# A change to a kernel

A Trainium2 kernel in raw Bass. Each change is traced through the code before it is run; then its result is given, and at the end why.

## The inputs

From the reference program:

~~~python
D_MODEL = 1024
BATCH = 1
SEQ = 256
DEPTH = 2
GRID_W = 64
CTX_LEN = 256
HEAD_DIM = 64
ROPE_FREQS = HEAD_DIM // 4
ROPE_THETA = 10000.0
ATTN_SCALE = HEAD_DIM ** -0.5
NEG_INF = -1e30
Q_BLOCK = 128
WINDOW = 128
A_HEADS = 8
A_KV = 2
W_HEADS = 8
W_KV = 2
HY_WIDTH = 512
HY_SHORT = 3
HY_BANDS = 16
HY_EMB = 1 + 2 * HY_BANDS
HY_HIDDEN = 64
HY_TARGET = 1e-2
HY_FAST_DECAY = 0.3
HY_SLOW_DECAY = 1.5
N_BRANCH = 3
N_GROUPS = 4
EXPERTS_PER_GROUP = 4
N_EXPERTS = N_GROUPS * EXPERTS_PER_GROUP
TOP_K = 2
D_EXPERT = 512
N_MOD = 6
EPS = 1e-6
IN_SPLITS = (A_HEADS * HEAD_DIM, A_KV * HEAD_DIM, A_KV * HEAD_DIM, 3 * HY_WIDTH,
             W_HEADS * HEAD_DIM, W_KV * HEAD_DIM, W_KV * HEAD_DIM, N_BRANCH * D_MODEL)
IN_OFFSETS = tuple(int(o) for o in np.cumsum(IN_SPLITS)[:-1])
D_IN = int(sum(IN_SPLITS))
F32 = jnp.float32
kernel_name = 'hybrid_flow_trunk'
~~~

The reference program's inputs, by name, type and shape:

~~~text
x: float32 [1, 256, 1024]
c: float32 [1, 1024]
ctx: float32 [1, 256, 1024]
c_ctx: float32 [1024]
ada_w: float32 [2, 1024, 6144]
ada_b: float32 [2, 6144]
norm1_g: float32 [2, 1024]
norm2_g: float32 [2, 1024]
w_in: float32 [2, 1024, 6144]
qk_g: float32 [2, 4, 64]
hy_short_w: float32 [2, 3, 1536]
hy_short_b: float32 [2, 1536]
hy_f_w1: float32 [2, 33, 64]
hy_f_b1: float32 [2, 64]
hy_f_freq: float32 [2, 64]
hy_f_w2: float32 [2, 64, 64]
hy_f_b2: float32 [2, 64]
hy_f_w3: float32 [2, 64, 1024]
hy_bias: float32 [2, 512]
sinks: float32 [2, 8]
w_branch: float32 [2, 3, 512, 1024]
w_out: float32 [2, 1024, 1024]
router_g_w: float32 [2, 1024, 4]
router_g_b: float32 [2, 4]
router_e_w: float32 [2, 1024, 16]
router_e_b: float32 [2, 16]
exp_w1: float32 [2, 16, 1024, 512]
exp_w3: float32 [2, 16, 1024, 512]
exp_w2: float32 [2, 16, 512, 1024]
~~~

## The kernel

This version passes the check below. Parts that the changes do not touch are left out, as marked.

~~~python
from contextlib import ExitStack
import numpy as np
import concourse.bass as bass
from concourse import mybir
F32 = mybir.dt.float32
ALU = mybir.AluOpType
ACT = mybir.ActivationFunctionType
AX_X = mybir.AxisListType.X
P = 128
D = 1024
KD = D // P
SEQ = 256
LAYERS = 2
HD = 64
HEADS = 8
HW = 512
CH = HW // P
NEXP = 16
NGRP = 4
DE = 512
FE = DE // P
HID = 64
EMB = 33
SLOTS = 3
SLOT = KD * 512
TT = 4
# ... lines 27 to 31 left out
def chained(engine, own, count):
    def link(ins, sem=None, value=None):
        if sem is None:
            count[0] += 1
            sem, value = own, count[0]
        ins.then_inc(sem, 1)
        engine.wait_ge(sem, value)
    return link
def tiles_of(l):
    return TT if l < LAYERS - 1 else 2
# ... lines 42 to 46 left out
def attention_steps(l):
    units = attention_units(l)
    steps = []
    for i in range(len(units) + LAG_O + 2):
# ... lines 51 to 56 left out
        j = i - LAG_O - 2
        if 0 <= j < len(units) and units[j][2] == HEADS - 1:
# ... lines 59 to 90 stand in the diff
            add((l, "QA", t), ALLB)
        for t in range(TT):
# ... lines 93 to 103 left out
        for step in attention_steps(l):
# ... lines 105 to 126 left out
        for half in range(2):
# ... lines 128 to 131 left out
        for t in range(T):
            add((l, "LG", t), ALLB)
# ... lines 134 to 148 stand in the diff
        for j in range(12):
            out.append(((l, "ADA", j), None))
        for what in ("QA", "KV", "QW"):
# ... lines 152 to 158 left out
        for half in range(2):
# ... lines 160 to 162 left out
                out.append(((l, what, e), None))
    return out
# ... lines 165 to 172 stand in the diff
    for n, (key, _) in enumerate(loads):
        total[n % SLOTS] += 32 if key[1] == "KV" else 16
        loaded_at.append(total[n % SLOTS])
    with ExitStack() as stack:
        def sb(name, shape):
            return stack.enter_context(nc.sbuf_tensor(name, shape, F32))
        def sem(name):
            return stack.enter_context(nc.semaphore(name))
        ps = [stack.enter_context(nc.psum_tensor(f"bank{b}", [P, 512], F32)) for b in range(8)]
        X = sb("X", [P, TT, D])
        HT = sb("HT", [P, KD, TT * P])
        ring = sb("ring", [P, SLOTS, SLOT])
        R1 = sb("R1", [P, 12 * 512])
        R2 = sb("R2", [P, TT * D])
        R3 = sb("R3", [P, 9216])
        KSG = sb("KSG", [P, 5 * HW])
        YA = sb("YA", [P, 2, 512])
        TMP = sb("TMP", [P, 4, 512])
        ident = sb("ident", [P, P])
        ones = sb("ones", [P, P])
        DF = sb("DF", [P, 2, 6 * P])
# ... lines 194 to 206 left out
        FW = sb("FW", [HID, LAYERS, 2, HID])
        MOD = sb("MOD", [P, 48, 2])
# ... lines 209 to 212 left out
        ST = sb("ST", [P, 64])
        HS = sb("HS", [P, 2, 4, HEADS])
        AT = sb("AT", [P, 2, 5, HEADS])
# ... lines 216 to 227 stand in the diff
        DEC = R3[:, 0:2048].rearrange("p (t h n) -> p t h n", t=2, h=2)
        W3 = R3[0:HID, 2048:3072]
        FH = R3[:, 3072:5120].rearrange("p (t h n) -> p t h n", t=2, h=2)
        FAB = R3[:, 5120:7168].rearrange("p (t h n) -> p t h n", t=2, h=2)
        FN = R3[:, 7168:7680]
        Z = R3[0:EMB, 7680:7936]
        FT = R3[0:HID, 7936:9216].rearrange("p (a n) -> p a n", a=5)
# ... lines 235 to 237 left out
        V = R3[:, 5120:6144].rearrange("p (t a n) -> p t a n", t=TT, a=2)
        QN = R3[:, 6144:8192].rearrange("p (t n) -> p t n", t=4)
# ... lines 240 to 245 stand in the diff
        bank_free = [sem(f"bank_free{b}") for b in range(8)]
        slot_loaded = [sem(f"slot_loaded{s}") for s in range(SLOTS)]
# ... lines 248 to 250 left out
        filter_loaded = sem("filter_loaded")
        out_stored = sem("out_stored")
        dve_steps = sem("dve_steps")
# ... lines 254 to 258 left out
        filter_sin = sem("filter_sin")
# ... lines 260 to 262 left out
        filter_abs = sem("filter_abs")
        filter_ab = sem("filter_ab")
# ... lines 265 to 276 left out
        yh_ready = sem("yh_ready")
# ... lines 278 to 283 stand in the diff
        def wait_bank(eng, key, more=0):
            b, n = fill_at[key]
            if n:
                eng.wait_ge(bank_free[b], more + n)
        def wait_full(eng, key, more=0):
            b, n = fill_at[key]
            eng.wait_ge(bank_full[b], more + n + 1)
# ... lines 291 to 296 stand in the diff
            return load_no[key] % SLOTS
        def wait_slot(eng, key, more=0):
            n = load_no[key]
            eng.wait_ge(slot_loaded[n % SLOTS], more + loaded_at[n])
        def slot(key):
            return ring[:, slot_of(key), :]
        def slot_kn(key):
            return slot(key).rearrange("p (k n) -> p k n", k=KD)
# ... lines 305 to 330 left out
        def _(sp):
# ... lines 332 to 348 left out
            def expert_source(l, what, e):
                w = {"W1": exp_w1, "W3": exp_w3, "W2": exp_w2}[what]
                return w[l, e].rearrange("(k p) n -> p k n", p=P)
            def wait_free(l, n, more=None):
# ... lines 353 to 355 left out
                if key[1] == "ADA" and key[2] < 11:
                    sp.wait_ge(ada_read, 11 * key[0] + key[2] + 1)
                elif key[1] == "ADA":
                    wait_full(sp, (key[0], "MOD"))
                elif last is None:
                    raise AssertionError(key)
                else:
                    wait_full(sp, last)
            sp.dma_start(X[:, 0:2, :], x[0].rearrange("(t p) d -> p t d", p=P)).then_inc(x_loaded, 16)
# ... lines 365 to 385 stand in the diff
                        dst = slot(key).rearrange("p (k a n) -> p k a n", k=KD, a=2)
                        for a in range(2):
                            n0 = 512 + 2304 * a
                            src = w_in[l].rearrange("(k p) n -> p k n", p=P)[:, :, n0:n0 + 256]
                            sp.dma_start(dst[:, :, a, :], src).then_inc(slot_loaded[n % SLOTS], 16)
                        continue
# ... lines 392 to 397 stand in the diff
                    kk = FE if what == "W2" else KD
                    sp.dma_start(slot((l, what, 0)).rearrange("p (k n) -> p k n", k=kk), expert_source(l, what, 0)) \
                        .then_inc(slot_loaded[n % SLOTS], 16)
# ... lines 401 to 415 stand in the diff
            sp.wait_ge(out_stored, 32)
        @block.gpsimd
        def _(pool):
            link = chained(pool, pool_steps, [0])
            nc.gpsimd.memset(ones[:, :], 1.0).then_inc(ones_ready, 1)
# ... lines 421 to 442 left out
        def _(act):
            link = chained(act, act_steps, [0])
            def read(ins, key, more=0):
                b, n = fill_at[key]
                link(ins, bank_free[b], more + n + 1)
# ... lines 448 to 471 left out
            small += [
                (DF[:, :, :], k_dft.rearrange("(t p) n -> p t n", p=P)),
                (IF[:, :, :], k_idft.rearrange("(t p) n -> p t n", p=P)),
# ... lines 475 to 480 stand in the diff
                act.dma_start(dst, src).then_inc(params_loaded, 16)
            act.wait_ge(params_loaded, 16 * SMALL)
            link(nc.scalar.activation(CR[:, :], CR[:, :], ACT.Silu), cond_ready, 1)
            def norm_squares(l, norm):
                T = TT if not norm else tiles_of(l)
                for t in range(T):
# ... lines 487 to 492 left out
                    if norm and t == 0:
                        wait_full(act, (l, "BR", 2, KD - 1))
# ... lines 495 to 507 left out
            def copy_out(dst, key, src=None):
                wait_full(act, key)
                read(nc.scalar.copy(dst, bank(key)[:, :] if src is None else src), key)
# ... lines 511 to 514 left out
            for l in range(LAYERS):
                T = tiles_of(l)
                N = T * P
# ... lines 518 to 521 left out
                for t in range(2):
                    for half in range(2):
                        j = 4 * l + 2 * t + half
                        wait_read(act, (l, "F3", t, half))
# ... lines 526 to 549 left out
                for i, s in yat.items():
                    if s[0] == "S":
                        _, kind, t, h = s
# ... lines 553 to 557 left out
                        if u >= 3:
                            prev = [k for k, v in units.items() if v == u - 3][0]
                            wait_full(act, (prev[0], "PT", *prev[1:]))
# ... lines 561 to 565 left out
                    elif s[0] == "YAT":
                        _, kind, t = s
# ... lines 568 to 572 left out
                for j, b in enumerate((1, 0, 2)):
                    for ch in range(KD):
# ... lines 575 to 577 left out
                        if i >= 0:
                            wait_read(act, (l, "BR", (1, 0, 2)[i // KD], i % KD))
                        read(nc.scalar.activation(TMP[:, ch % 2, 0:N], bank(key)[:, 0:N], ACT.Sigmoid), key)
                norm_squares(l, 1)
# ... lines 582 to 596 stand in the diff
            link = chained(dve, dve_steps, steps)
            tt, ts, stt = nc.vector.tensor_tensor, nc.vector.tensor_scalar, nc.vector.scalar_tensor_tensor
            def read(ins, key, more=0):
                b, n = fill_at[key]
                link(ins, bank_free[b], more + n + 1)
# ... lines 602 to 681 left out
            dve.wait_ge(params_loaded, 16 * SMALL)
            link(ts(NSINK[:, :, :], SINK[:, :, :], -1.0, None, ALU.mult))
            for l in range(LAYERS):
# ... lines 685 to 688 left out
                if l == 0:
                    wait_full(dve, (l, "C"))
                    read(nc.vector.tensor_copy(CC[:, :], bank((l, "C"))[:, 0:16]), (l, "C"))
# ... lines 692 to 767 left out
                for s in attention_steps(l):
                    if s[0] == "S":
# ... lines 770 to 777 left out
                        if u >= 4:
                            prev = [k for k, v in units.items() if v == u - 4][0]
                            wait_read(dve, (prev[0], "S", *prev[1:]))
# ... lines 781 to 793 left out
                    elif s[0] == "O" and s[3] == HEADS - 1:
# ... lines 795 to 803 left out
                        if g >= 2:
                            prev = [k for k, v in groups.items() if v == g - 2][0]
                            wait_full(dve, (prev[0], "YAT", *prev[1:]))
# ... lines 807 to 848 left out
                for half in range(2):
                    cols = slice(512 * half, 512 * half + 512)
# ... lines 851 to 882 left out
                for e4 in range(4):
                    link(nc.vector.tensor_copy(RT[:, 6, 0:T, e4:NEXP:4], og))
                op(le, le, RT[:, 6, 0:T, :], ALU.mult)
# ... lines 886 to 898 stand in the diff
                link(nc.vector.tensor_reduce(sg_, RT[:, 1, 0:T, 0:4], AX_X, ALU.add))
# ... lines 900 to 902 left out
                op(r2, r1, RT[:, 1, 0:T, 4:5], ALU.mult)
# ... lines 904 to 931 stand in the diff
                    link(tt(X[:, t, :], X[:, t, :], FACC[:, t, :], ALU.add),
                                experts_done, (T0 if l else 0) + t + 1)
        @block.tensor
        def _(pe):
            mm = nc.tensor.matmul
            def product(key, dst, pairs):
                for i, (a, b) in enumerate(pairs):
                    ins = mm(dst, a, b, start=(i == 0), stop=(i == len(pairs) - 1))
                return ins
# ... lines 941 to 965 left out
            def query_transposes(l, what, src_what, t):
# ... lines 967 to 969 left out
                for h in range(4):
# ... lines 971 to 976 stand in the diff
                T = tiles_of(l)
                N = T * P
# ... lines 979 to 981 left out
                if l == 0:
                    key = (l, "C")
# ... lines 984 to 1020 stand in the diff
                    for q in range(4):
# ... lines 1022 to 1029 left out
                wait_read(pe, (l, "N1", KD - 1))
# ... lines 1031 to 1061 left out
                for s in attention_steps(l):
                    if s[0] == "S":
                        _, kind, t, h = s
# ... lines 1065 to 1071 left out
                    elif s[0] == "PT":
# ... lines 1073 to 1075 left out
                        wait_read(pe, (l, "S", kind, t, h))
# ... lines 1077 to 1130 left out
                for b in (1, 0, 2):
                    wait_slot(pe, (l, "BR", b))
                    wb = slot((l, "BR", b)).rearrange("p (k n) -> p k n", k=CH)
                    if b == 1:
                        pe.wait_ge(yh_ready, CH * seqs[(l, T // 2 - 1)] + CH)
# ... lines 1136 to 1151 left out
                pe.wait_ge(merged, KD * l + KD)
# ... lines 1153 to 1161 left out
                wait_read(pe, (l, "N2", KD - 1))
                for t in range(T):
                    key = (l, "LG", t)
                    wait_bank(pe, key)
# ... lines 1166 to 1196 stand in the diff
    f = np.arange(n)
    ang = 2 * np.pi * np.outer(t, f) / (2 * n)
# ... lines 1199 to 1221 left out
    s = np.stack([-np.sin(a), np.sin(a)], axis=2).reshape(n, HD)
    rope = np.stack([c, s], axis=1)
# ... lines 1224 to 1230 stand in the diff
        "router_g_w", "router_g_b", "router_e_w", "router_e_b", "exp_w1", "exp_w3", "exp_w2"]
def kernel(**inputs):
# ... lines 1233 to 1245 left out
~~~

## The check

Each version is built for the chip and then run in the instruction-level simulator with its race detector on. The run must end, and the outputs must be finite and agree with the reference within bounds. A version can fail by a data race, a semaphore race, a deadlock, NaN or inf, wrong values, a read of memory that it has not written, or a refusal by the build. The simulator fills memory that was never written with NaN and refuses most reads of bytes that still belong to an earlier tile.

## Change 1, to the kernel above

~~~diff
--- before.py
+++ after.py
@@ -59,32 +59,32 @@
             steps.append(("YAT", *units[j][:2]))
     return steps
 ALLB = tuple(range(8))
-MOE_H1, MOE_H3, MOE_Y = (0, 1), (2, 3), (4, 5, 6, 7)
+CAP = (112, 64)
+FILTER_BANKS = tuple(range(7))
+SC_BANKS = (7, 5, 6)
+OVER_AT = {(what, i): (2 * w + i % 2, i // 2) for w, what in enumerate(("H1", "H3")) for i in range(FE)}
 def plan_fills():
-    at, count, turn = {}, [0] * 8, {}
+    at, count, turn, per = {}, [0] * 8, {}, {}
     def add(key, banks):
         t = turn.get(banks, 0)
         turn[banks] = t + 1
         b = banks[t % len(banks)]
         at[key] = (b, count[b])
         count[b] += 1
-    def repeat(banks, more):
-        for b in banks:
-            count[b] += more
     for l in range(LAYERS):
         T = tiles_of(l)
         add((l, "PR"), ALLB)
         if l == 0:
             add((l, "C"), ALLB)
+        add((l, "MOD"), (7,))
         for k in ("F1", "F2"):
-            add((l, k), ALLB)
+            add((l, k), FILTER_BANKS)
         for t in range(2):
             for half in range(2):
-                add((l, "F3", t, half), ALLB)
-        add((l, "FN"), ALLB)
+                add((l, "F3", t, half), FILTER_BANKS)
+        add((l, "FN"), FILTER_BANKS)
         for m in range(5):
-            add((l, "FK", m), ALLB)
-        add((l, "MOD"), ALLB)
+            add((l, "FK", m), FILTER_BANKS)
         for k in range(KD):
             add((l, "N1", k), ALLB)
         for t in range(T):
@@ -134,15 +134,29 @@
         for s in range(T // 2):
             for half in range(2):
                 add((l, "GB", 1, s, half), ALLB)
-        for i in range(FE):
-            add((l, "H1", i), MOE_H1)
-            add((l, "H3", i), MOE_H3)
         for t in range(T):
             for half in range(2):
-                add((l, "Y", t, half), MOE_Y)
-        repeat(MOE_H1 + MOE_H3, (NEXP - 1) * FE // 2)
-        repeat(MOE_Y, (NEXP - 1) * T // 2)
-    return at
+                add((l, "TK", t, half), ALLB)
+        add((l, "RANK"), ALLB)
+        scatters = [(t, half) for t in range(T) for half in range(2)]
+        for half in range(2):
+            add((l, "GA0", half), (3 + half,))
+        before = list(count)
+        add((l, "ST"), (2,))
+        add((l, "H1"), (0,))
+        add((l, "H3"), (1,))
+        for i, (t, half) in enumerate(scatters):
+            add((l, "SC", t, half), SC_BANKS[i % 3:i % 3 + 1])
+        for half in range(2):
+            add((l, "GA", half), (3 + half,))
+        for half in range(2):
+            add((l, "Y", half), (5 + half,))
+        for b in range(8):
+            per[(l, b)] = count[b] - before[b]
+            count[b] += (NEXP - 1) * per[(l, b)]
+        for i, (t, half) in enumerate(scatters):
+            add((l, "SCL", t, half), SC_BANKS[i % 3:i % 3 + 1])
+    return at, per
 def weight_loads():
     out = []
     for l in range(LAYERS):
@@ -165,8 +179,8 @@
 def build(nc, x, c, ctx_in, c_ctx, ada_w, ada_b, norm1_g, norm2_g, w_in, qk_g, hy_short_w, hy_short_b, hy_f_w1,
           hy_f_b1, hy_f_freq, hy_f_w2, hy_f_b2, hy_f_w3, hy_bias, sinks, w_branch, w_out, router_g_w, router_g_b,
           router_e_w, router_e_b, exp_w1, exp_w3, exp_w2, k_ident, k_dft, k_idft, k_decay, k_z, k_rope, k_mask,
-          k_first, out):
-    fill_at = plan_fills()
+          k_first, k_tri, k_iota, out):
+    fill_at, fills_per_expert = plan_fills()
     loads = weight_loads()
     load_no = {key: n for n, (key, _) in enumerate(loads)}
     loaded_at, total = [], [0] * SLOTS
@@ -216,12 +230,19 @@
         NMX = sb("NMX", [P, 4])
         CMB = sb("CMB", [P, TT, NEXP])
         CE = sb("CE", [P, TT])
+        TRI = sb("TRI", [P, P])
+        IOTA = sb("IOTA", [P, P])
+        POS = sb("POS", [P, TT, NEXP + 1])
+        CMBX = sb("CMBX", [P, TT, NEXP + 1])
+        PCOL = sb("PCOL", [P, TT])
+        FLAG = stack.enter_context(nc.sbuf_tensor("FLAG", [P, 1], mybir.dt.int32))
         HALF = sb("HALF", [P, 16])
         KS = KSG[:, :].rearrange("p (m n) -> p m n", m=5)
         GB = KSG[:, 0:2 * D].rearrange("p (s d) -> p s d", s=2)
         UC = R1[:, :].rearrange("p (c n) -> p c n", c=12)
         MT = R1[:, 2048:6144].rearrange("p (k n) -> p k n", k=KD)
         GH = R1[:, 0:2048].rearrange("p (f n) -> p f n", f=FE)
+        GM = [R1[:, 0:4 * c] for c in CAP]
         XN = R2[:, :].rearrange("p (t d) -> p t d", t=TT)
         YT = R2[:, :].rearrange("p (a c n) -> p a c n", a=2, c=CH)
         FACC = R2[:, :].rearrange("p (t d) -> p t d", t=TT)
@@ -240,6 +261,11 @@
         PB = R3[:, 6144:7680].rearrange("p (t n) -> p t n", t=3)
         PTB = R3[:, 7680:9216].rearrange("p (t n) -> p t n", t=3)
         RT = R3[:, 5120:5888].rearrange("p (a t n) -> p a t n", a=12, t=TT)
+        S = R3[:, 0:512].rearrange("p (t n) -> p t n", t=TT)
+        XG = R3[:, 512:1536].rearrange("p (k n) -> p k n", k=KD)
+        YE = R3[:, 1536:2560]
+        STB = R3[:, 2560:3072]
+        TOK = R1[:, 2048:6144].rearrange("p (t d) -> p t d", t=TT)
         VT = R3[:, 0:2048].rearrange("p (t n) -> p t n", t=TT)
         YS = R3[:, 2048:6144].rearrange("p (s f n) -> p s f n", s=2, f=4)
         bank_full = [sem(f"bank_full{b}") for b in range(8)]
@@ -278,6 +304,13 @@
         residual_added = sem("residual_added")
         logits_ready = sem("logits_ready")
         logits_exp = sem("logits_exp")
+        sel_ready = sem("sel_ready")
+        places_ready = sem("places_ready")
+        flag_ready = sem("flag_ready")
+        over_full = [[sem(f"over_full{l}_{b}") for b in range(8)] for l in range(LAYERS)]
+        over_free = [[sem(f"over_free{l}_{b}") for b in range(8)] for l in range(LAYERS)]
+        over_steps = [sem(f"over_steps{l}") for l in range(LAYERS)]
+        over_loaded = [[sem(f"over_loaded{l}_{s}") for s in range(3)] for l in range(LAYERS)]
         experts_done = sem("experts_done")
         def bank(key):
             return ps[fill_at[key][0]]
@@ -291,6 +324,22 @@
         def wait_read(eng, key, more=0):
             b, n = fill_at[key]
             eng.wait_ge(bank_free[b], more + n + 1)
+        def turn(key, e, n):
+            return e * fills_per_expert[(key[0], fill_at[key][0])] + n
+        def wait_bank_e(eng, key, e):
+            b, n = fill_at[key]
+            eng.wait_ge(bank_free[b], turn(key, e, n))
+        def wait_full_e(eng, key, e, back=0):
+            b, n = fill_at[key]
+            eng.wait_ge(bank_full[b], turn(key, e, n + 1 - back * fills_per_expert[(key[0], b)]))
+        def wait_read_e(eng, key, e, back=0):
+            b, n = fill_at[key]
+            eng.wait_ge(bank_free[b], turn(key, e, n + 1 - back * fills_per_expert[(key[0], b)]))
+        def over_bank(key, T):
+            if key[0] == "Y":
+                j = 2 * key[1] + key[2]
+                return 4 + j % 4, j // 4, T // 2
+            return (*OVER_AT[key], 2)
         def full(ins, key):
             ins.then_inc(bank_full[fill_at[key][0]], 1)
         def slot_of(key):
@@ -365,21 +414,15 @@
             sp.dma_start(X[:, 2:4, :], ctx_in[0].rearrange("(t p) d -> p t d", p=P)).then_inc(x_loaded, 16)
             for l in range(LAYERS):
                 T = tiles_of(l)
-                if l:
-                    wait_full(sp, (l - 1, "INV", tiles_of(l - 1) // 2 - 1, CH - 1))
-                sp.dma_start(Z, k_z).then_inc(filter_loaded, 16)
-                sp.dma_start(W3, hy_f_w3[l]).then_inc(filter_loaded, 16)
-                sp.dma_start(DEC, k_decay.rearrange("(t p) h n -> p t h n", p=P)).then_inc(filter_loaded, 16)
                 for n, (key, _) in enumerate(loads):
                     if key[0] != l or key[1] in ("W1", "W3", "W2"):
                         continue
                     if n >= SLOTS and loads[n - SLOTS][1] is None and loads[n - SLOTS][0][1] in ("W1", "W3", "W2"):
                         pk = loads[n - SLOTS][0]
-                        pl, pT = pk[0], tiles_of(pk[0])
                         if pk[1] == "W2":
-                            wait_full(sp, (pl, "Y", pT - 1, 1), (NEXP - 1) * pT // 2)
+                            wait_full_e(sp, (pk[0], "Y", 1), NEXP - 1)
                         else:
-                            wait_full(sp, (pl, "H3", FE - 1), (NEXP - 1) * FE // 2)
+                            wait_full_e(sp, (pk[0], "H1" if pk[1] == "W1" else "H3"), NEXP - 1)
                     else:
                         wait_free(l, n)
                     if key[1] == "KV":
@@ -392,6 +435,12 @@
                     kk = 4 if key[1] == "BR" else KD
                     sp.dma_start(slot(key).rearrange("p (k n) -> p k n", k=kk), source(key)) \
                         .then_inc(slot_loaded[n % SLOTS], 16)
+                    if key[1:] == ("ADA", 2):
+                        if l:
+                            wait_full(sp, (l - 1, "SCL", tiles_of(l - 1) - 1, 1))
+                        sp.dma_start(Z, k_z).then_inc(filter_loaded, 16)
+                        sp.dma_start(W3, hy_f_w3[l]).then_inc(filter_loaded, 16)
+                        sp.dma_start(DEC, k_decay.rearrange("(t p) h n -> p t h n", p=P)).then_inc(filter_loaded, 16)
                 for what in ("W1", "W3", "W2"):
                     n = load_no[(l, what, 0)]
                     wait_free(l, n)
@@ -401,15 +450,28 @@
                 with sp.Fori(1, NEXP) as e:
                     for what in ("W1", "W3", "W2"):
                         n = load_no[(l, what, 0)]
-                        if what == "W2":
-                            b, m = fill_at[(l, "Y", T - 1, 1)]
-                            sp.wait_ge(bank_full[b], e * (T // 2) + (m + 1 - T // 2))
-                        else:
-                            b, m = fill_at[(l, "H3", FE - 1)]
-                            sp.wait_ge(bank_full[b], e * (FE // 2) + (m + 1 - FE // 2))
+                        wait_full_e(sp, (l, *{"W1": ("H1",), "W3": ("H3",), "W2": ("Y", 1)}[what]), e, back=1)
                         kk = FE if what == "W2" else KD
                         sp.dma_start(slot((l, what, 0)).rearrange("p (k n) -> p k n", k=kk),
                                      expert_source(l, what, e)).then_inc(slot_loaded[n % SLOTS], 16)
+                sp.wait_ge(flag_ready, l + 1)
+                over = sp.value_load(FLAG[0:1, 0:1], min_val=0, max_val=1)
+                with sp.If(over > 0):
+                    wait_full_e(sp, (l, "Y", 1), NEXP - 1)
+                    for j, what in enumerate(("W1", "W3", "W2")):
+                        kk = FE if what == "W2" else KD
+                        sp.dma_start(ring[:, j, :].rearrange("p (k n) -> p k n", k=kk), expert_source(l, what, 0)) \
+                            .then_inc(over_loaded[l][j], 16)
+                    with sp.Fori(1, NEXP) as e:
+                        for j, what in enumerate(("W1", "W3", "W2")):
+                            b, n, per = over_bank(("Y", T - 1, 1) if what == "W2" else ("H3", FE - 1), T)
+                            sp.wait_ge(over_full[l][b], e * per + (n + 1 - per))
+                            kk = FE if what == "W2" else KD
+                            sp.dma_start(ring[:, j, :].rearrange("p (k n) -> p k n", k=kk),
+                                         expert_source(l, what, e)).then_inc(over_loaded[l][j], 16)
+                    for key in (("H3", FE - 1), ("Y", T - 1, 1)):
+                        b, n, per = over_bank(key, T)
+                        sp.wait_ge(over_full[l][b], NEXP * per)
             for t in range(2):
                 sp.wait_ge(experts_done, T0 + t + 1)
                 sp.dma_start(out[0, t * P:(t + 1) * P, :], X[:, t, :]).then_inc(out_stored, 16)
@@ -475,6 +537,8 @@
                 (ROPE[:, :, :, :], k_rope.rearrange("(t p) a n -> p t a n", p=P)),
                 (MASK[:, :, :], k_mask.rearrange("(t p) n -> p t n", p=P)),
                 (FIRST[:, :], k_first.partition_broadcast(P)),
+                (TRI[:, :], k_tri),
+                (IOTA[:, :], k_iota.partition_broadcast(P)),
             ]
             assert len(small) == SMALL
             for dst, src in small:
@@ -582,15 +646,42 @@
                 copy_gates(l, 1)
                 act.wait_ge(logits_ready, l + 1)
                 link(nc.scalar.activation(RT[:, 1, 0:T, 0:5], RT[:, 0, 0:T, 0:5], ACT.Exp), logits_exp, l + 1)
+                for t in range(T):
+                    for half in range(2):
+                        copy_out(TOK[:, t, 512 * half:512 * half + 512], (l, "TK", t, half))
+                C = CAP[l]
+                for half in range(2):
+                    key = (l, "GA0", half)
+                    copy_out(XG[:, 4 * half:4 * half + 4, 0:C], key,
+                             bank(key)[:, 0:4 * C].rearrange("p (k n) -> p k n", k=4))
                 with act.Fori(0, NEXP) as e:
-                    for i in range(FE):
-                        key = (l, "H1", i)
-                        wait_full(act, key, e * (FE // 2))
-                        prev = (l, "H3", (i - 2) % FE)
-                        b, n = fill_at[prev]
-                        act.wait_ge(bank_free[b], e * (FE // 2) + (n + 1 - (FE // 2 if i < 2 else 0)))
-                        b, n = fill_at[key]
-                        nc.scalar.activation(TMP[:, i % 2, 0:N], bank(key)[:, 0:N], ACT.Silu).then_inc(bank_free[b], 1)
+                    wait_full_e(act, (l, "H1"), e)
+                    wait_read_e(act, (l, "H3"), e, back=1)
+                    nc.scalar.activation(TMP[:, 0, 0:4 * C], bank((l, "H1"))[:, 0:4 * C], ACT.Silu) \
+                        .then_inc(bank_free[fill_at[(l, "H1")][0]], 1)
+                    for half in range(2):
+                        key = (l, "GA", half)
+                        wait_full_e(act, key, e)
+                        nc.scalar.copy(XG[:, 4 * half:4 * half + 4, 0:C],
+                                       bank(key)[:, 0:4 * C].rearrange("p (k n) -> p k n", k=4)) \
+                            .then_inc(bank_free[fill_at[key][0]], 1)
+                    for half in range(2):
+                        key = (l, "Y", half)
+                        wait_full_e(act, key, e)
+                        nc.scalar.copy(YE[0:C, 512 * half:512 * half + 512], bank(key)[0:C, :]) \
+                            .then_inc(bank_free[fill_at[key][0]], 1)
+                act.wait_ge(flag_ready, l + 1)
+                over = act.value_load(FLAG[0:1, 0:1], min_val=0, max_val=1)
+                with act.If(over > 0):
+                    with act.Fori(0, NEXP) as e:
+                        for i in range(FE):
+                            b, n, per = over_bank(("H1", i), T)
+                            act.wait_ge(over_full[l][b], e * per + (n + 1))
+                            b2, n2, _ = over_bank(("H3", (i - 2) % FE), T)
+                            act.wait_ge(over_free[l][b2], e * per + (n2 + 2 - (per if i < 2 else 0)))
+                            nc.scalar.activation(TMP[:, i % 2, 0:N], ps[b][:, 0:N], ACT.Silu) \
+                                .then_inc(over_free[l][b], 1)
+                    act.wait_ge(over_free[l][over_bank(("H3", FE - 1), T)[0]], NEXP * 2 + 1)
         @block.vector
         def _(dve):
             steps = [0]
@@ -886,13 +977,14 @@
                 link(ts(RT[:, 6, 0:T, :], RT[:, 6, 0:T, :], BIG, -BIG, ALU.mult, ALU.add))
                 op(le, le, RT[:, 6, 0:T, :], ALU.add)
                 m1, m2 = RT[:, 4, 0:T, 1:2], RT[:, 4, 0:T, 2:3]
-                e1, e2 = RT[:, 7, 0:T, :], RT[:, 8, 0:T, :]
+                e1, e2, sel = RT[:, 7, 0:T, :], RT[:, 8, 0:T, :], RT[:, 9, 0:T, :]
                 red(m1, le)
                 first_of_max(e1, le, m1, fe, NEXP)
                 link(ts(RT[:, 6, 0:T, :], e1, -3 * BIG, None, ALU.mult))
                 op(le, le, RT[:, 6, 0:T, :], ALU.add)
                 red(m2, le)
                 first_of_max(e2, le, m2, fe, NEXP)
+                link(tt(sel, e1, e2, ALU.add), sel_ready, l + 1)
                 link(tt(RT[:, 0, 0:T, 4:5], m2, m1, ALU.subtract), logits_ready, l + 1)
                 dve.wait_ge(logits_exp, l + 1)
                 sg_, r2, r1 = RT[:, 4, 0:T, 3:4], RT[:, 4, 0:T, 4:5], RT[:, 4, 0:T, 5:6]
@@ -904,28 +996,92 @@
                 op(e1, e1, r1.to_broadcast([P, T, NEXP]), ALU.mult)
                 op(e2, e2, r2.to_broadcast([P, T, NEXP]), ALU.mult)
                 link(tt(CMB[:, 0:T, :], e1, e2, ALU.add))
+                C = CAP[l]
+                link(nc.vector.memset(CMBX[:, :, 0:1], 0.0))
+                link(nc.vector.memset(POS[:, :, NEXP:NEXP + 1], -1.0))
+                link(nc.vector.tensor_copy(CMBX[:, 0:T, 1:NEXP + 1], CMB[:, 0:T, :]))
+                key = (l, "RANK")
+                wait_full(dve, key)
+                rank = bank(key)[:, 0:T * NEXP].rearrange("p (t n) -> p t n", t=T)
+                rk, far = RT[:, 10, 0:T, :], RT[:, 6, 0:T, :]
+                link(ts(rk, rank, 1.0, None, ALU.add))
+                link(nc.vector.tensor_reduce(ST[:, 40:41], bank(key)[:, T * NEXP:(T + 1) * NEXP], AX_X, ALU.max))
+                read(ts(far, rank, float(C), None, ALU.is_ge), key)
+                link(tt(rk, rk, sel, ALU.mult))
+                link(ts(POS[:, 0:T, 0:NEXP], rk, -1.0, None, ALU.add))
+                link(tt(CMB[:, 0:T, :], CMB[:, 0:T, :], far, ALU.mult))
+                link(ts(FLAG[:, :], ST[:, 40:41], float(C), None, ALU.is_gt), flag_ready, l + 1)
                 link(nc.vector.memset(FACC[:, 0:T, :], 0.0))
+                link(nc.vector.memset(YE, 0.0))
+                link(nc.vector.memset(STB, 0.0))
+                places = (NEXP + 1) * l
+                for t in range(T):
+                    ins = ts(S[:, t, 0:C], IOTA[:, 0:C], POS[:, t, 0:1], None, ALU.is_equal)
+                    if t < T - 1:
+                        link(ins)
+                    else:
+                        link(ins, places_ready, places + 1)
                 base = steps[0]
                 with dve.Fori(0, NEXP) as e:
-                    for i in range(FE):
-                        key = (l, "H3", i)
-                        wait_full(dve, key, e * (FE // 2))
-                        wait_read(dve, (l, "H1", i), e * (FE // 2))
-                        b, n = fill_at[key]
-                        tt(GH[:, i, 0:N], TMP[:, i % 2, 0:N], bank(key)[:, 0:N], ALU.mult).then_inc(bank_free[b], 1)
-                    nc.vector.tensor_copy(CE[:, 0:T], CMB[:, 0:T, bass.ds(e, 1)].rearrange("p t a -> p (t a)")) \
+                    nc.vector.tensor_copy(PCOL[:, 0:T], POS[:, 0:T, bass.ds(e + 1, 1)].rearrange("p t a -> p (t a)")) \
                         .then_inc(dve_steps, 1)
-                    dve.wait_ge(dve_steps, e + (base + 1))
+                    dve.wait_ge(dve_steps, 2 * e + (base + 1))
+                    wait_full_e(dve, (l, "ST"), e)
+                    for t in range(T):
+                        ins = ts(S[:, t, 0:C], IOTA[:, 0:C], PCOL[:, t:t + 1], None, ALU.is_equal)
+                    ins.then_inc(places_ready, 1)
+                    key = (l, "H3")
+                    wait_full_e(dve, key, e)
+                    wait_read_e(dve, (l, "H1"), e)
+                    tt(GM[l], TMP[:, 0, 0:4 * C], bank(key)[:, 0:4 * C], ALU.mult) \
+                        .then_inc(bank_free[fill_at[key][0]], 1)
+                    nc.vector.tensor_copy(CE[:, 0:T], CMBX[:, 0:T, bass.ds(e, 1)].rearrange("p t a -> p (t a)")) \
+                        .then_inc(dve_steps, 1)
+                    dve.wait_ge(dve_steps, 2 * e + (base + 2))
                     for t in range(T):
                         for half in range(2):
-                            key = (l, "Y", t, half)
-                            wait_full(dve, key, e * (T // 2))
-                            b, n = fill_at[key]
+                            key = (l, "SC", t, half)
+                            wait_full_e(dve, key, e)
                             cols = slice(512 * half, 512 * half + 512)
                             stt(FACC[:, t, cols], bank(key)[:, :], CE[:, t:t + 1], FACC[:, t, cols],
-                                ALU.mult, ALU.add).then_inc(bank_free[b], 1)
-                steps[0] = base + NEXP
-                wait_read(dve, (l, "Y", T - 1, 1), (NEXP - 1) * (T // 2))
+                                ALU.mult, ALU.add).then_inc(bank_free[fill_at[key][0]], 1)
+                    key = (l, "ST")
+                    nc.vector.tensor_copy(STB[0:C, 0:N], bank(key)[0:C, 0:N]).then_inc(bank_free[fill_at[key][0]], 1)
+                steps[0] = base + 2 * NEXP
+                wait_read_e(dve, (l, "ST"), NEXP - 1)
+                link(nc.vector.tensor_copy(CE[:, 0:T], CMBX[:, 0:T, NEXP]))
+                for t in range(T):
+                    for half in range(2):
+                        key = (l, "SCL", t, half)
+                        wait_full(dve, key)
+                        cols = slice(512 * half, 512 * half + 512)
+                        read(stt(FACC[:, t, cols], bank(key)[:, :], CE[:, t:t + 1], FACC[:, t, cols],
+                                 ALU.mult, ALU.add), key)
+                over = dve.value_load(FLAG[0:1, 0:1], min_val=0, max_val=1)
+                with dve.If(over > 0):
+                    for b in range(8):
+                        dve.sem_inc(over_free[l][b], 1)
+                    with dve.Fori(0, NEXP) as e:
+                        for i in range(FE):
+                            b1, n1, per = over_bank(("H1", i), T)
+                            b, n, _ = over_bank(("H3", i), T)
+                            dve.wait_ge(over_full[l][b], e * per + (n + 1))
+                            dve.wait_ge(over_free[l][b1], e * per + (n1 + 2))
+                            tt(GH[:, i, 0:N], TMP[:, i % 2, 0:N], ps[b][:, 0:N], ALU.mult) \
+                                .then_inc(over_free[l][b], 1)
+                        nc.vector.tensor_copy(CE[:, 0:T],
+                                              CMB[:, 0:T, bass.ds(e, 1)].rearrange("p t a -> p (t a)")) \
+                            .then_inc(over_steps[l], 1)
+                        dve.wait_ge(over_steps[l], e + 1)
+                        for t in range(T):
+                            for half in range(2):
+                                b, n, per = over_bank(("Y", t, half), T)
+                                dve.wait_ge(over_full[l][b], e * per + (n + 1))
+                                cols = slice(512 * half, 512 * half + 512)
+                                stt(FACC[:, t, cols], ps[b][:, :], CE[:, t:t + 1], FACC[:, t, cols],
+                                    ALU.mult, ALU.add).then_inc(over_free[l][b], 1)
+                    b, n, per = over_bank(("Y", T - 1, 1), T)
+                    dve.wait_ge(over_free[l][b], NEXP * per + 1)
                 wait_read(dve, (l, "GB", 1, T // 2 - 1, 1))
                 for t in range(T):
                     link(tt(FACC[:, t, :], FACC[:, t, :], GB[:, t // 2, :], ALU.mult))
@@ -971,6 +1127,38 @@
                     ins = nc.tensor.transpose(bank(key)[:, h * P:(h + 1) * P], QN[:, t, h * P:(h + 1) * P],
                                               ident[:, :])
                 full(ins, key)
+            def filter_step(l, step):
+                if step == 0:
+                    key = (l, "F1")
+                    pe.wait_ge(filter_loaded, 48 * (l + 1))
+                    wait_bank(pe, key)
+                    full(mm(bank(key)[0:HID, 0:SEQ], FW[0:EMB, l, 0, :], Z, start=True, stop=True), key)
+                elif step == 1:
+                    key = (l, "F2")
+                    pe.wait_ge(filter_sin, 2 * l + 1)
+                    wait_bank(pe, key)
+                    full(mm(bank(key)[0:HID, 0:SEQ], FW[:, l, 1, :], FT[:, 3, :], start=True, stop=True), key)
+                elif step == 2:
+                    pe.wait_ge(filter_sin, 2 * l + 2)
+                    for t in range(2):
+                        for half in range(2):
+                            key = (l, "F3", t, half)
+                            wait_bank(pe, key)
+                            full(mm(bank(key)[:, :], FT[:, 4, t * P:(t + 1) * P], W3[:, 512 * half:512 * half + 512],
+                                    start=True, stop=True), key)
+                elif step == 3:
+                    key = (l, "FN")
+                    wait_bank(pe, key)
+                    pe.wait_ge(filter_abs, 4 * l + 4)
+                    full(product(key, bank(key)[:, :],
+                                 [(ones[:, :], DEC[:, t, h, :]) for t in range(2) for h in range(2)]), key)
+                else:
+                    pe.wait_ge(filter_ab, 2 * l + 2)
+                    for m in range(5):
+                        key = (l, "FK", m)
+                        wait_bank(pe, key)
+                        full(product(key, bank(key)[:, :], [(DF[:, t, m * P:(m + 1) * P], FAB[:, t, int(m >= 3), :])
+                                                            for t in range(2)]), key)
             pe.wait_ge(params_loaded, 16 * SMALL)
             pe.wait_ge(ones_ready, 2)
             for l in range(LAYERS):
@@ -984,37 +1172,13 @@
                     pe.wait_ge(cond_ready, 1)
                     wait_bank(pe, key)
                     full(nc.tensor.transpose(bank(key)[:, 0:16], CR[:, :], ident[0:16, 0:16]), key)
-                key = (l, "F1")
-                pe.wait_ge(filter_loaded, 48 * (l + 1))
-                wait_bank(pe, key)
-                full(mm(bank(key)[0:HID, 0:SEQ], FW[0:EMB, l, 0, :], Z, start=True, stop=True), key)
-                key = (l, "F2")
-                pe.wait_ge(filter_sin, 2 * l + 1)
-                wait_bank(pe, key)
-                full(mm(bank(key)[0:HID, 0:SEQ], FW[:, l, 1, :], FT[:, 3, :], start=True, stop=True), key)
-                pe.wait_ge(filter_sin, 2 * l + 2)
-                for t in range(2):
-                    for half in range(2):
-                        key = (l, "F3", t, half)
-                        wait_bank(pe, key)
-                        full(mm(bank(key)[:, :], FT[:, 4, t * P:(t + 1) * P], W3[:, 512 * half:512 * half + 512],
-                                start=True, stop=True), key)
-                key = (l, "FN")
-                wait_bank(pe, key)
-                pe.wait_ge(filter_abs, 4 * l + 4)
-                full(product(key, bank(key)[:, :], [(ones[:, :], DEC[:, t, h, :]) for t in range(2) for h in range(2)]),
-                     key)
-                pe.wait_ge(filter_ab, 2 * l + 2)
-                for m in range(5):
-                    key = (l, "FK", m)
-                    wait_bank(pe, key)
-                    full(product(key, bank(key)[:, :], [(DF[:, t, m * P:(m + 1) * P], FAB[:, t, int(m >= 3), :])
-                                                        for t in range(2)]), key)
                 key = (l, "MOD")
                 wait_read(pe, (0, "C"))
                 wait_bank(pe, key)
                 cc = CC[:, :].rearrange("p (s k) -> p k s", s=2)
                 for j in range(12):
+                    if j in (4, 6, 7, 9, 10):
+                        filter_step(l, (4, 6, 7, 9, 10).index(j))
                     lk = (l, "ADA", j)
                     wait_slot(pe, lk)
                     w = slot_kn(lk)
@@ -1166,31 +1330,108 @@
                     full(product(key, bank(key)[:, 0:20], [(HT[:, k, t * P:(t + 1) * P], RW[:, l, k, :])
                                                            for k in range(KD)]), key)
                 gate_rows(l, 1)
+                C = CAP[l]
+                for t in range(T):
+                    for half in range(2):
+                        key = (l, "TK", t, half)
+                        wait_bank(pe, key)
+                        for q in range(4):
+                            ins = nc.tensor.transpose(bank(key)[:, q * P:(q + 1) * P],
+                                                      HT[:, 4 * half + q, t * P:(t + 1) * P], ident[:, :])
+                        full(ins, key)
+                key = (l, "RANK")
+                wait_bank(pe, key)
+                pe.wait_ge(sel_ready, l + 1)
+                sel = RT[:, 9, :, :]
+                for t in range(T):
+                    product(key, bank(key)[:, t * NEXP:(t + 1) * NEXP],
+                            [(TRI[:, :] if u == t else ones[:, :], sel[:, u, :]) for u in range(t + 1)])
+                full(product(key, bank(key)[:, T * NEXP:(T + 1) * NEXP], [(ones[:, :], sel[:, u, :]) for u in range(T)]),
+                     key)
+                def gather(key):
+                    for q in range(4):
+                        k = 4 * key[2] + q
+                        ins = product(key, bank(key)[:, q * C:(q + 1) * C],
+                                      [(TOK[:, t, k * P:(k + 1) * P], S[:, t, 0:C]) for t in range(T)])
+                    full(ins, key)
+                def scatter(key):
+                    _, _, t, half = key
+                    full(mm(bank(key)[:, :], STB[0:C, t * P:(t + 1) * P], YE[0:C, 512 * half:512 * half + 512],
+                            start=True, stop=True), key)
+                pe.wait_ge(places_ready, (NEXP + 1) * l + 1)
+                wait_read(pe, (l, "TK", T - 1, 1))
+                for half in range(2):
+                    wait_bank(pe, (l, "GA0", half))
+                    gather((l, "GA0", half))
                 with pe.Fori(0, NEXP) as e:
-                    wait_slot(pe, (l, "W1", 0), e * 16)
-                    wait_slot(pe, (l, "W3", 0), e * 16)
-                    w1 = slot_kn((l, "W1", 0))
-                    w3 = slot_kn((l, "W3", 0))
-                    for i in range(FE):
-                        for what, w in (("H1", w1), ("H3", w3)):
-                            key = (l, what, i)
-                            b, n = fill_at[key]
-                            pe.wait_ge(bank_free[b], e * (FE // 2) + n)
-                            full(product(key, bank(key)[:, 0:N], [(w[:, k, i * P:(i + 1) * P], HT[:, k, 0:N])
-                                                                  for k in range(KD)]), key)
+                    key = (l, "ST")
+                    wait_bank_e(pe, key, e)
+                    for t in range(T):
+                        ins = mm(bank(key)[0:C, t * P:(t + 1) * P], S[:, t, 0:C], ident[:, :], start=True, stop=True)
+                    full(ins, key)
+                    wait_read_e(pe, (l, "GA", 1), e, back=1)
+                    for what, lk in (("H1", "W1"), ("H3", "W3")):
+                        key = (l, what)
+                        wait_slot(pe, (l, lk, 0), e * 16)
+                        w = slot_kn((l, lk, 0))
+                        wait_bank_e(pe, key, e)
+                        for i in range(FE):
+                            ins = product(key, bank(key)[:, i * C:(i + 1) * C],
+                                          [(w[:, k, i * P:(i + 1) * P], XG[:, k, 0:C]) for k in range(KD)])
+                        full(ins, key)
+                    wait_read_e(pe, (l, "Y", 1), e, back=1)
+                    wait_read_e(pe, (l, "ST"), e, back=1)
+                    for t in range(T):
+                        for half in range(2):
+                            wait_bank_e(pe, (l, "SC", t, half), e)
+                            scatter((l, "SC", t, half))
+                    pe.wait_ge(places_ready, e + ((NEXP + 1) * l + 2))
+                    for half in range(2):
+                        wait_bank_e(pe, (l, "GA", half), e)
+                        gather((l, "GA", half))
                     wait_slot(pe, (l, "W2", 0), e * 16)
                     w2 = slot((l, "W2", 0)).rearrange("p (k n) -> p k n", k=FE)
-                    for i in (FE - 2, FE - 1):
-                        wait_read(pe, (l, "H3", i), e * (FE // 2))
-                    for t in range(T):
-                        for half in range(2):
-                            key = (l, "Y", t, half)
-                            b, n = fill_at[key]
-                            pe.wait_ge(bank_free[b], e * (T // 2) + n)
-                            full(product(key, bank(key)[:, :],
-                                         [(GH[:, k, t * P:(t + 1) * P], w2[:, k, 512 * half:512 * half + 512])
-                                          for k in range(FE)]), key)
-SMALL = 3 + 17 * LAYERS + 5
+                    wait_read_e(pe, (l, "H3"), e)
+                    gm = GM[l].rearrange("p (f n) -> p f n", f=FE)
+                    for half in range(2):
+                        key = (l, "Y", half)
+                        wait_bank_e(pe, key, e)
+                        full(product(key, bank(key)[0:C, :], [(gm[:, k, :], w2[:, k, 512 * half:512 * half + 512])
+                                                              for k in range(FE)]), key)
+                wait_read_e(pe, (l, "Y", 1), NEXP - 1)
+                wait_read_e(pe, (l, "ST"), NEXP - 1)
+                for t in range(T):
+                    for half in range(2):
+                        wait_bank(pe, (l, "SCL", t, half))
+                        scatter((l, "SCL", t, half))
+                pe.wait_ge(flag_ready, l + 1)
+                over = pe.value_load(FLAG[0:1, 0:1], min_val=0, max_val=1)
+                with pe.If(over > 0):
+                    with pe.Fori(0, NEXP) as e:
+                        for j in range(2):
+                            pe.wait_ge(over_loaded[l][j], e * 16 + 16)
+                        for i in range(FE):
+                            for j, what in enumerate(("H1", "H3")):
+                                b, n, per = over_bank((what, i), T)
+                                w = ring[:, j, :].rearrange("p (k n) -> p k n", k=KD)
+                                pe.wait_ge(over_free[l][b], e * per + (n + 1))
+                                product(None, ps[b][:, 0:N], [(w[:, k, i * P:(i + 1) * P], HT[:, k, 0:N])
+                                                              for k in range(KD)]).then_inc(over_full[l][b], 1)
+                        pe.wait_ge(over_loaded[l][2], e * 16 + 16)
+                        w2 = ring[:, 2, :].rearrange("p (k n) -> p k n", k=FE)
+                        for i in (FE - 2, FE - 1):
+                            b, n, per = over_bank(("H3", i), T)
+                            pe.wait_ge(over_free[l][b], e * per + (n + 2))
+                        for t in range(T):
+                            for half in range(2):
+                                b, n, per = over_bank(("Y", t, half), T)
+                                pe.wait_ge(over_free[l][b], e * per + (n + 1))
+                                product(None, ps[b][:, :],
+                                        [(GH[:, k, t * P:(t + 1) * P], w2[:, k, 512 * half:512 * half + 512])
+                                         for k in range(FE)]).then_inc(over_full[l][b], 1)
+                    for b in range(4, 8):
+                        pe.wait_ge(over_free[l][b], NEXP * (T // 2) + 1)
+SMALL = 3 + 17 * LAYERS + 7
 def constants():
     n = SEQ
     t = np.arange(n)
@@ -1224,7 +1465,7 @@
     mask = np.where(np.abs(np.arange(n)[None] - np.arange(n)[:, None]) <= 128, 0.0, -BIG)
     first = np.concatenate([np.arange(4, 0, -1), np.arange(16, 0, -1)])
     out = {"k_ident": np.eye(P), "k_dft": dft, "k_idft": idft, "k_decay": dec2, "k_z": z, "k_rope": rope,
-           "k_mask": mask, "k_first": first}
+           "k_mask": mask, "k_first": first, "k_tri": np.triu(np.ones((P, P)), 1), "k_iota": np.arange(P)}
     return {k: np.ascontiguousarray(v, dtype=np.float32) for k, v in out.items()}
 _INS = ["x", "c", "ctx", "c_ctx", "ada_w", "ada_b", "norm1_g", "norm2_g", "w_in", "qk_g", "hy_short_w", "hy_short_b",
         "hy_f_w1", "hy_f_b1", "hy_f_freq", "hy_f_w2", "hy_f_b2", "hy_f_w3", "hy_bias", "sinks", "w_branch", "w_out",
~~~

### Trace

1. Hunks in order.
   - `plan_fills`: MOD alone on bank 7, filter fills on banks 0-6. New fills are TK, RANK, GA0, ST, H1, H3, SC, GA, Y and SCL, and `per` holds fills per expert.
   - Signature: `k_tri`, `k_iota`.
   - SBUF: TRI, IOTA, POS, CMBX, PCOL, FLAG; GM in R1; S, XG, YE, STB in R3[0:3072]; TOK in R1[2048:6144].
   - Semaphores: `sel_ready`, `places_ready`, `flag_ready`, `over_*`. Helpers: `turn`, `wait_*_e`, `over_bank`.
   - SP: filter loads move behind ADA 2; W loads use new waits; an overflow branch is added.
   - ACT, DVE, PE: the expert loop becomes gather, expert, scatter one trip late, plus an overflow branch. PE interleaves `filter_step` with the MOD loop.
   - SMALL and the constants grow by two.

2. Bank counts, layer 0. `SC_BANKS` (7,5,6) over 8 scatters gives bank 7 three fills, bank 5 three, bank 6 two. Y adds one each to 5 and 6. So per is 1,1,1,1,1,4,3,3. In layer 1 (4 scatters) banks 5, 6, 7 have 2 each. PE issues ST, H1, H3, SC, GA, Y, the order of the `add` calls, and SCL is added after `count[b] += (NEXP - 1) * per`. Every fill passes `wait_bank_e` or `wait_bank`, so increments of one bank from ACT and DVE are serialised although two engines free banks 5 and 6.

3. Do the `back=1` waits underflow at e=0? Y half 1 on bank 6 has n=before+2, so the value is before+3-3=before: every older read, nothing of this loop. ST and H3 give before too. GA half 1 gives before[4], taken after GA0 was added, so it is GA0's read. At e=1 each asks for trip 0's read, and at e=15 trip 14's.

4. What is in S, and when? Before the loop S is expert 0 and `places_ready` reaches 17l+1, for which PE waits before GA0. Trip e: ST transposes S(e); DVE does `wait_full_e(dve, (l, "ST"), e)` and writes S(e+1) from `bass.ds(e + 1, 1)`, raising the semaphore to 17l+2+e, exactly PE's wait before GA. At e=15 column 16 of POS is read, memset to -1, so S is zero and the surplus gather is harmless. PE ran GA(e-1) before ST(e), so the overwrite cannot meet a late gather.

5. Scatter lag. Trip e scatters YE(e-1) with STB(e-1) and weight `CMBX[..., e]`, which is CMB column e-1. At e=0 YE, STB and CMBX column 0 are memset zeros, and those memsets are linked ahead of `places_ready`. SCL uses column NEXP, expert 15. STB(e) is written after all SC(e) fulls; YE(e) after Y(e) full, which PE issues after SC(e). Both overwrites are covered.

6. PE waits only GA half 1 and Y half 1, while half 0 is freed on another bank. Could half 0 of XG or YE be unfinished? Both copies are ACT instructions in sequence. The Trainium skill states ScalarE and VectorE queues are strict FIFO and that an engine-attached update fires on completion, so the later copy's increment covers the earlier one. It gives no explicit sentence on completion order between two ACT writes; a residual doubt remains. The S builds with only the last increment rest on the same footing.

7. Same-engine reads on DVE need waits, as results may be stale. PCOL: `dve.wait_ge(dve_steps, 2 * e + (base + 1))`. CE: `base + 2`. Two increments per trip, `steps[0] = base + 2 * NEXP`; at e=15 the last value is base+32, agreeing. FACC at trip e+1 follows the bank's free-and-refill chain. PCOL and CE overwrites follow older reads in FIFO.

8. Cycle check. DVE trip e needs H3 full and ACT's H1 read; ACT H1 needs H3's read of e-1. PE's SC needs DVE reads of earlier SC fills, which come after GM. ACT then takes GA and Y. PE's ST(e) needs DVE's end of trip e-1, which needs only SC(e-1). No cycle.

9. Rank arithmetic. TRI is strictly upper, so lhsT sums tokens before m; earlier tiles use ones. RANK covers 80 columns, one bank. Each group finishes before the next start clears bits, and data stays. POS is rank for chosen and -1 otherwise; ranks of C or more match no IOTA column below C. CMBX is copied before CMB is masked by `far`, so overflow tokens are added once. Whether RT[:, 9], RT[:, 10] or ST[:, 40] has another user is in left-out lines.

10. Operands and overlaps. 4C=448 or 256 fits a bank and TMP. GM [128,4,C] times w2 gives [C,512]; STB [C,128] times YE gives [128,512]. DVE operations have at most one PSUM tensor. TOK overwrites MT: ACT's copy waits for TK full, and PE read MT earlier. S, XG, YE and STB lie below RT at 5120. GH occupies R1[0:2048], clear of TOK.

11. Filter move. PE reaches step 0 at j=4, after ADA 2 was consumed; SP queues Z, W3, DEC behind ADA 2, without needing a later ADA, so `filter_loaded` reaches 48(l+1). In layer 1 SP first waits for SCL's last full: PE is done with S, YE, STB, and ACT's final XG write precedes its Y copy, for which PE waited. MOD's partial sums sit in bank 7 and filter starts in 0-6, so no bits are cleared. Step 4 runs at j=10, before MOD full, keeping consumers' filter-before-MOD order. FK0 in layer 0 returns to bank 0 and waits for F1's read.

12. Weights. W1's wait for H1(e-1) suffices, as only H1 uses W1; W3 and W2 likewise. Next-layer ADA loads wait for trip 15.

13. Overflow branch. FLAG is linked on `flag_ready`; each engine waits, then loads it. DVE raises `over_free` by 1 after all SCL reads. H1 on banks 0/1, H3 on 2/3, two fills each; Y on 4-7 with T/2. ACT i=0: e*2+1; i=2: e*2+2; PE e*per+n+1: all match. SP refills after e*2 on bank 3. Final waits are 2*16+1 on H3 and 16*(T/2)+1 on Y. Ring slots are taken only after Y(15) and left after the last fulls.

14. Space and counts: growth is about 1.6 KB; the total includes unseen allocations. SMALL goes from +5 to +7 for two DMAs, and `k_tri`, `k_iota` follow the signature order.

15. Nothing found breaks an order or a value. The riskiest access is PE's read of XG and YE halves freed on another bank, closed by ACT's FIFO order with `wait_read_e(pe, (l, "GA", 1), e, back=1)` for XG and `wait_read_e(pe, (l, "Y", 1), e, back=1)` for YE. Remaining doubt lies in hidden scratch columns and space. The forecast is a pass.

Verdict before the run: it passes the check (chance of passing: 73 in 100).

### Result

The version passed the check.

## Why change 1 passed

A near version failed with a data race:

~~~text
RaceCondition: Single-core race (core 0)
WRITE(CE) without proper synchronization with prior op READ(CE) which is DVE instruction #784, but this WRITE is only synchronized with DVE instructions through #783.
[cut]
~~~

From that version to this one:

~~~diff
--- before.py
+++ after.py
@@ -1049,4 +1049,5 @@
                     nc.vector.tensor_copy(STB[0:C, 0:N], bank(key)[0:C, 0:N]).then_inc(bank_free[fill_at[key][0]], 1)
                 steps[0] = base + 2 * NEXP
+                wait_read_e(dve, (l, "ST"), NEXP - 1)
                 link(nc.vector.tensor_copy(CE[:, 0:T], CMBX[:, 0:T, NEXP]))
                 for t in range(T):
@@ -1367,5 +1368,5 @@
                     wait_bank_e(pe, key, e)
                     for t in range(T):
-                        ins = nc.tensor.transpose(bank(key)[0:C, t * P:(t + 1) * P], S[:, t, 0:C], ident[:, :])
+                        ins = mm(bank(key)[0:C, t * P:(t + 1) * P], S[:, t, 0:C], ident[:, :], start=True, stop=True)
                     full(ins, key)
                     wait_read_e(pe, (l, "GA", 1), e, back=1)
~~~

The fragile place is the reuse of `CE` after the expert loop. In trip 15 the eight (layer 0) or four (layer 1) `stt(FACC[:, t, cols], bank(key)[:, :], CE[:, t:t + 1], ...)` read `CE`. Their increments go to banks 5, 6 and 7, and DVE waits on none of them. Then `link(nc.vector.tensor_copy(CE[:, 0:T], CMBX[:, 0:T, NEXP]))` overwrites it.

Inside the loop the next trip's `dve.wait_ge(dve_steps, 2 * e + (base + 1))` covers this: it awaits the `PCOL` copy, issued after those reads. Trip 15 has no next trip. `wait_read_e(dve, (l, "ST"), NEXP - 1)` takes its place: it awaits the last `STB` copy, issued after every `stt`, so the `CE` readers are done too.

The near version lacks that line, and its message says so: the `CE` write is synchronized through #783 while #784 reads `CE`, likely one of trip 15's `stt` instructions. The deciding rule comes from the message: issue order within DVE does not order a write after a read; a wait or an explicit drain must. The skill page calls VectorE strict FIFO but asks for a semaphore on the same-engine read-after-write. Whether the near version would misbehave on a chip is not run.

The trace in hindsight. The forecast was right. Step 7 came closest but closed the `CE` reuse by a wrong cause. "PCOL and CE overwrites follow older reads in FIFO" is false as protection: by the near message queue order does not suffice. `PCOL` is covered by the wait for `2 * e + (base + 2)`, `CE` in the loop by the next trip's wait for `2 * e + (base + 1)`, and after the loop by `wait_read_e(dve, (l, "ST"), NEXP - 1)`, which no step quotes for DVE. Steps 2, 3 and 13 recount correctly. The pass settles step 6's doubt for the checker, and steps 9 and 14's doubts about hidden scratch and space, which rested on left-out lines. Whether a run entered the overflow branch is not shown.

To carry over. When a loop reuses a scratch tile under a wait that the next trip supplies, check the first overwrite after the loop for a wait of its own that covers the last trip's readers, even on one engine.
